# A change to a kernel

A Trainium2 kernel in Tile. Each change is traced through the code before it is run; then its result is given, and at the end why.

## The inputs

From the reference program:

~~~python
D_MODEL = 1024
BATCH = 1
SEQ = 512
DEPTH = 1
N_MEM = 256
N_BRANCH = 4
W_BRANCH = D_MODEL // 2
POOL_WINDOWS = (2, 4, 8, 16)
POOL_GROUP = W_BRANCH // len(POOL_WINDOWS)
DIL_GROUPS = ((128, 1), (512, 4), (2048, 16))
ATT_HEADS = 8
ATT_HEAD_DIM = W_BRANCH // ATT_HEADS
SSM_GROUP = 16
SSM_GROUPS = W_BRANCH // SSM_GROUP
SSM_STATE = 64
SGU_CHUNK = 128
SGU_GROUPS = 4
SGU_GROUP_DIM = W_BRANCH // SGU_GROUPS
X_HEADS = 4
X_HEAD_DIM = 128
D_FF = 4 * D_MODEL
REL_BUCKETS = 32
REL_MAX_DIST = 2048
EPS = 1e-6
NEG_INF = -1e30
N_ATT_COLS = 3 * len(DIL_GROUPS) * W_BRANCH
OFF_POOL = 0
OFF_ATT = OFF_POOL + W_BRANCH
OFF_SSM = OFF_ATT + N_ATT_COLS
OFF_SGU = OFF_SSM + W_BRANCH
OFF_GATE = OFF_SGU + 2 * W_BRANCH
IN_WIDTH = OFF_GATE + N_BRANCH * D_MODEL
kernel_name = 'hybrid_gated_parallel_mixer_block'
~~~

The reference program's inputs, by name, type and shape:

~~~text
x: float32 [1, 512, 1024]
mem: float32 [1, 256, 1024]
rel_bias: float32 [32, 24]
g_mix_pre: float32 [1, 1024]
g_mix_post: float32 [1, 1024]
w_in: float32 [1, 1024, 10752]
gate_b: float32 [1, 4, 1024]
pool_w: float32 [1, 4, 128, 128]
pool_scale: float32 [1, 512]
a_re: float32 [1, 32, 64]
a_im: float32 [1, 32, 64]
log_dt: float32 [1, 32]
b_re: float32 [1, 32, 64, 16]
b_im: float32 [1, 32, 64, 16]
c_re: float32 [1, 32, 16, 64]
c_im: float32 [1, 32, 16, 64]
d_skip: float32 [1, 512]
w_glu: float32 [1, 512, 512]
b_glu: float32 [1, 512]
sgu_ln_g: float32 [1, 512]
sgu_ln_b: float32 [1, 512]
w_s: float32 [1, 4, 128, 128]
b_s: float32 [1, 4, 128]
w_up: float32 [1, 4, 512, 1024]
w_out: float32 [1, 1024, 1024]
g_x_pre: float32 [1, 1024]
g_x_post: float32 [1, 1024]
g_mem: float32 [1, 1024]
w_cq: float32 [1, 1024, 512]
w_ckv: float32 [1, 1024, 1024]
w_co: float32 [1, 512, 1024]
g_ff_pre: float32 [1, 1024]
g_ff_post: float32 [1, 1024]
w_ff1: float32 [1, 1024, 4096]
w_ff2: float32 [1, 4096, 1024]
~~~

## The kernel

This version passes the check below. Parts that the changes do not touch are left out, as marked.

~~~python
from contextlib import ExitStack
import numpy as np
import concourse.bass as bass
import concourse.tile as tile
from concourse import mybir
from concourse._compat import with_exitstack
F32 = mybir.dt.float32
F32R = mybir.dt.float32r
AF = mybir.ActivationFunctionType
ALU = mybir.AluOpType
P = 128
T = 512
D = 1024
EPS = 1e-6
NEG = -1e30
HEADS = 8
NPAIR = 4
NST = 16
NPRE = 5
DILS = (1, 4, 16)
BANDS = (128, 128, 32)
OFF_POOL = 0
OFF_Q = 512
OFF_K = OFF_Q + 1536
OFF_V = OFF_K + 1536
OFF_SSM = 5120
OFF_SGU = OFF_SSM + 512
OFF_GATE = OFF_SGU + 1024
V_GMIX, V_GMEM, V_GATEB, V_POOLS, V_DSK, V_BGLU, V_ARE, V_AIM, V_LDT = 0, 8, 16, 48, 52, 56, 60, 76, 92
NV = 108
R_MIXPOST, R_XPRE, R_XPOST, R_FFPRE, R_FFPOST, R_LN, R_BS = range(7)
C_ID, C_TRI, C_CNT, C_SEL = 0, 128, 256, 320
NC_ = 320 + 512
INV2PI = float(np.float32(1.0 / (2.0 * np.pi)))
MAGIC = float(np.float32(1.5 * 2.0 ** 23))
# ... lines 36 to 38 left out
PI_LIM = float(np.float32(3.1415925))
HALF_PI = float(np.float32(np.pi / 2))
def chunk_order():
    o = [("L", "w_in", OFF_SSM), ("L", "w_in", OFF_SSM + 128), ("L", "w_in", OFF_POOL + 384), ("L", "w_in", OFF_POOL + 256)]
    o += [("L", "w_in", OFF_POOL + 128), ("L", "w_in", OFF_POOL)]
    o += [("R", "w_in", k, OFF_SGU + 512) for k in range(4)]
    o += [("L", "w_in", OFF_SGU + 128 * c) for c in range(4)]
    def gates(b):
        r = []
        for cp in range(4):
            r += [("L", "w_in", OFF_GATE + b * D + 128 * c) for c in (2 * cp, 2 * cp + 1)]
            r += [("U", "w_up", b, cp)]
        return r
    o += gates(0)
    o += [("L", "w_in", OFF_SSM + 256), ("L", "w_in", OFF_SSM + 384)]
    o += gates(3)
    for g in range(3):
        o += [("R", "w_in", k, OFF_V + 512 * g) for k in range(4)]
    for hp in range(NPAIR):
        for g in range(3):
            o += [("L", "w_in", OFF_Q + 512 * g + 128 * hp), ("L", "w_in", OFF_K + 512 * g + 128 * hp)]
    o += [("U", "w_glu", 0, cp) for cp in range(2)]
    o += gates(2)
    o += gates(1)
    early = [("P", "w_ff1", 128 * c) for c in range(NPRE)]
    for h in range(2):
        for k in range(4):
            o += [("R", "w_out", k, 512 * h)]
            if (h, k) in ((0, 1), (0, 2), (0, 3)):
                o += [early.pop(0)]
    o += [("L", "w_ckv", 128 * c) for c in range(4)]
    for k in range(4):
        o += [("R", "w_ckv", k, 512)]
    for c in range(4):
        o += [("L", "w_cq", 128 * c)]
        if c in (1, 3):
            o += [early.pop(0)]
    o += [("R", "w_co", k, 512 * h) for k in range(2) for h in range(2)]
    o += [("L", "w_ff1", 128 * c) for c in range(NPRE, 32)]
    o += [("R", "w_ff2", k, 512 * h) for h in range(2) for k in range(16)]
    return o
def host_chunk(w, d):
    if d[0] in "LP":
        return w[:, d[2]:d[2] + 128].reshape(8, 128, 128).transpose(1, 0, 2)
    if d[0] == "U":
        return w[d[2]][:, d[3] * 256:d[3] * 256 + 256].reshape(4, 128, 2, 128).transpose(1, 2, 0, 3)
    return w[d[2] * 256:d[2] * 256 + 256, d[3]:d[3] + 512].reshape(2, 128, 512).transpose(1, 0, 2)
@with_exitstack
def body(ctx: ExitStack, tc: tile.TileContext, xT, xn, memT, wch, vec, rows, cst, biasT, poolw, wsT, bst, cbd, out):
    nc = tc.nc
    ctx.enter_context(tc.manual_schedule())
    order = chunk_order()
    NGEN = 52
    NBIG = 12
    WB = [NBIG // 2]
    RB = 3
    LA = 3
    PER = 8
    NWARM = 12
    con = ctx.enter_context(tc.tile_pool(name="con", bufs=1))
    wraw = ctx.enter_context(tc.tile_pool(name="wraw", bufs=RB))
    whl = ctx.enter_context(tc.tile_pool(name="whl", bufs=NBIG))
    hp_ = ctx.enter_context(tc.tile_pool(name="hp", bufs=1))
    gen = ctx.enter_context(tc.tile_pool(name="gen", bufs=NGEN))
    sm = ctx.enter_context(tc.tile_pool(name="sm", bufs=24))
    ps = ctx.enter_context(tc.tile_pool(name="ps", bufs=8, space=bass.MemoryType.PSUM))
    act, dve, pool, pe, sp = nc.scalar, nc.vector, nc.gpsimd, nc.tensor, nc.sync
    def G(name, dt=F32, shape=None):
        return gen.tile(shape or [P, 512], dt, name=name, tag="g")
    def S(name, n=16, dt=F32):
        return sm.tile([P, n], dt, name=name, tag="s")
    def bank(name):
        return ps.tile([P, 512], F32, name=name, tag="b")
    def f32(a):
        return a.bitcast(F32)
    def acopy(o, i, scale=1.0):
        act.activation(out=o, in_=i, func=AF.Copy, scale=scale)
    def lo_of(lo, hi, src, scale=1.0):
        if isinstance(scale, float) and scale == 1.0:
            dve.tensor_sub(out=lo, in0=src, in1=f32(hi))
        else:
            dve.scalar_tensor_tensor(out=lo, in0=src, scalar=scale, in1=f32(hi), op0=ALU.mult, op1=ALU.subtract)
    fore, back = [], []
    def tick(ahead=True):
        if ahead:
            pump()
        for q in (fore, back):
            for g in list(q):
                if next(g, "end") == "end":
                    q.remove(g)
    def later(g):
        fore.append(g)
    def now(g):
        if next(g, "end") != "end":
            fore.append(g)
    def finish(g):
        while g in fore or g in back:
            tick()
    def drain():
        while fore:
            tick()
    def split(hi, lo, src, scale=1.0):
        acopy(hi, src, scale)
        yield
        lo_of(lo, hi, src, scale)
        yield
    raws, queue, pre, at = [], [], [], [0, 0, 0, 0]
    def fetch(parts=1):
        raw = wraw.tile([P, 1024], F32, name="wr", tag="wr")
        for i in range(parts):
            c = slice(1024 * i // parts, 1024 * (i + 1) // parts)
            sp.dma_start(out=raw[:, c], in_=wch[at[0]][:, c])
        raws.append(raw)
        at[0] += 1
    def issue(parts=1):
        raw = raws.pop(0)
        if order[at[1]][0] == "P":
            pre.append([])
            for i in range(2):
                c = slice(512 * i, 512 * i + 512)
                hi, lo = G("ph", F32R), G("pl", F32R)
                acopy(hi, raw[:, c])
                dve.tensor_sub(out=lo, in0=raw[:, c], in1=f32(hi))
                pre[-1].append((hi, lo))
            at[1] += 1
            return
        hi = whl.tile([P, 1024], F32R, name="wh", tag="w")
        lo = whl.tile([P, 1024], F32R, name="wl", tag="w")
        for i in range(parts):
            c = slice(1024 * i // parts, 1024 * (i + 1) // parts)
            acopy(hi[:, c], raw[:, c])
            dve.tensor_sub(out=lo[:, c], in0=raw[:, c], in1=f32(hi[:, c]))
        queue.append((hi, lo))
        at[1] += 1
    def pump():
        if at[1] < len(order) and (order[at[1]][0] == "P" or len(queue) < min(LA, WB[0] - at[3])):
            while len(raws) < 1:
                fetch()
            issue()
        while at[0] < min(len(order), at[1] + RB - 1):
            fetch()
    def chunk(*d, keep=0):
        while order[at[2]][0] == "P":
            at[2] += 1
        assert order[at[2]] == d, (order[at[2]], d)
        at[2] += 1
        at[3] = keep
        while not queue:
            pump()
        at[3] = keep + 1
        hi, lo = queue.pop(0)
        v, n = {"L": ("p (k c) -> p k c", {"k": 8}), "U": ("p (c k m) -> p c k m", {"c": 2, "k": 4}),
                "R": ("p (k c) -> p k c", {"k": 2})}[d[0]]
        return hi.rearrange(v, **n), lo.rearrange(v, **n)
    def mm3(o, lh, ll, rh, rl, start, stop):
        pe.matmul(out=o, lhsT=lh, rhs=rh, start=start, stop=False)
        pe.matmul(out=o, lhsT=lh, rhs=rl, start=False, stop=False)
        pe.matmul(out=o, lhsT=ll, rhs=rh, start=False, stop=stop)
    def proj(d, ah, al, n=T):
        wh, wl = chunk(*d)
        b = bank("pj")
        for k in range(8):
            mm3(b[:, :n], wh[:, k], wl[:, k], ah(k), al(k), k == 0, k == 7)
            if k == 3 and n == T:
                tick()
        tick()
        return b
    ct = con.tile([P, NC_], F32, name="ct")
    vt = con.tile([P, NV], F32, name="vt")
    ident = ct[:, C_ID:C_ID + 128]
    ones = con.tile([P, P], F32, name="ones")
    mhalf = con.tile([P, 16], F32, name="mhalf")
    mone = con.tile([P, 16], F32, name="mone")
    econ = con.tile([P, 16], F32, name="econ")
    rs0 = con.tile([P, 4], F32, name="rs0")
    selr = con.tile([16, 512], F32R, name="selr")
    gbh = con.tile([P, 32], F32, name="gbh")
    bgh = con.tile([P, 4], F32, name="bgh")
    hh = hp_.tile([P, 8, T], F32R, name="hh", tag="hh")
    hl = hp_.tile([P, 8, T], F32R, name="hl", tag="hl")
    def kth(t):
        return lambda k: t[:, k]
    def gx(k):
        return vt[:, V_GMIX + k:V_GMIX + k + 1]
    xk = [G("xk") for k in range(8)]
    xh = [G("xh", F32R) for k in range(8)]
    xl = [G("xl", F32R) for k in range(8)]
    PIECES = (slice(0, 256), slice(256, 512), slice(512, 1024))
    pair = [wraw.tile([P, 1024], F32, name="wr", tag="wr") for _ in range(2)]
    sp.dma_start(out=vt, in_=vec)
    for n, c in enumerate(PIECES):
        for j in range(2):
            sp.dma_start(out=pair[j][:, c], in_=wch[j][:, c])
            sp.dma_start(out=xk[2 * n + j], in_=xT[:, 2 * n + j])
    for k in (6, 7):
        sp.dma_start(out=xk[k], in_=xT[:, k])
    at[0] = 2
    fetch()
    sp.dma_start(out=ct, in_=cst)
    dve.memset(ones, 1.0)
    dve.memset(mhalf, -0.5)
    dve.memset(mone, -1.0)
    dve.memset(econ, float(np.float32(np.e)))
    acopy(rs0, ones[:, 0:4])
    wu = bank("wu")
    for _ in range(NWARM):
        pe.matmul(out=wu[:, 0:P], lhsT=ones, rhs=ones, start=True, stop=True)
    def xsplit(k):
        acopy(xh[k], xk[k], gx(k))
        lo_of(xl[k], xh[k], xk[k], gx(k))
    pair_hl = [[whl.tile([P, 1024], F32R, name=n, tag="w") for n in ("wh", "wl")] for _ in range(2)]
    for n, c in enumerate(PIECES):
        for j in range(2):
            hi, lo = pair_hl[j]
            acopy(hi[:, c], pair[j][:, c])
            xsplit(2 * n + j)
            dve.tensor_sub(out=lo[:, c], in0=pair[j][:, c], in1=f32(hi[:, c]))
    for k in (6, 7):
        xsplit(k)
    at[1] = at[2] = 2
    def rstd(o, ss, n, scale):
        v = S("var")
        dve.tensor_scalar(out=v[:, :n], in0=ss, scalar1=scale, scalar2=EPS, op0=ALU.mult, op1=ALU.add)
        pool.tensor_tensor(out=o, in0=v[:, :n], in1=mhalf[:, :n], op=ALU.pow)
    def rstd1(o, ms, e):
        v = S("var")
        pool.tensor_scalar(out=v[:, 0:1], in0=ms, scalar1=e, scalar2=None, op0=ALU.add)
        pool.tensor_tensor(out=o, in0=v[:, 0:1], in1=mhalf[:, 0:1], op=ALU.pow)
    def sums(b, acc, nt):
        for i in range(nt):
            pe.matmul(out=b[:, i:i + 1], lhsT=acc[:, i * P:(i + 1) * P], rhs=ones[:, 0:1], start=True, stop=True)
    def spread(b, nt, rs):
        rstd(rs[:, :nt], b[:, :nt], nt, 1.0 / D)
        dg = G("dg")
        for i in range(nt):
            dve.tensor_scalar(out=dg[:, i * P:(i + 1) * P], in0=ident, scalar1=rs[:, i:i + 1], scalar2=None, op0=ALU.mult)
        return dg
    def spread_mm(r, dg, nt):
        for i in range(nt):
            pe.matmul(out=r[:, i * P:(i + 1) * P], lhsT=ones, rhs=dg[:, i * P:(i + 1) * P], start=True, stop=True)
    mag = con.tile([P, NST], F32, name="mag")
    Mc = con.tile([P, NST, 9], F32, name="Mc")
    Ms = con.tile([P, NST, 9], F32, name="Ms")
    Cp = [G(f"Cp{i}", F32, [P, 8, 2, 32]) for i in range(2)]
    EC = G("EC", F32, [P, NST, 32])
    ES = G("ES", F32, [P, NST, 32])
    def ts(o, a, s1, op0, s2=None, op1=None):
        if s2 is None:
            pool.tensor_scalar(out=o, in0=a, scalar1=s1, scalar2=None, op0=op0)
        else:
            pool.tensor_scalar(out=o, in0=a, scalar1=s1, scalar2=s2, op0=op0, op1=op1)
    def tt(o, a, b, op):
        pool.tensor_tensor(out=o, in0=a, in1=b, op=op)
    MUL, ADD, SUB = ALU.mult, ALU.add, ALU.subtract
    seeded = []
    def ssm_params():
        wk = G("wk", F32, [P, 32, 16])
        ids = iter(range(32))
        def N():
            return wk[:, next(ids)]
        are, aim, ldt = (vt[:, c:c + 16] for c in (V_ARE, V_AIM, V_LDT))
        lre, dt, a, th = N(), N(), N(), N()
# ... lines 301 to 321 left out
        tt(ab, ab, kf, ADD)
        act.activation(out=Ms.rearrange("p j l -> p (j l)"), in_=ang, func=AF.Sin)
        act.activation(out=Mc.rearrange("p j l -> p (j l)"), in_=ab, func=AF.Sin)
        act.activation(out=hs, in_=hs, func=AF.Sin)
        yield
        pool.memset(EC[:, :, 0:1], 1.0)
        pool.memset(ES[:, :, 0:1], 0.0)
        tmp = G("stmp", F32, [P, NST, 32])
        for lv in range(5):
# ... lines 331 to 340 left out
            if lv > 1:
                yield
        seeded.append(True)
        yield
        tt(mag, econ, a, ALU.pow)
# ... lines 346 to 379 left out
        for _ in range(26):
# ... lines 381 to 394 left out
    u_t, ust, gy = {}, {}, {}
    def ssm_u(i, b, r=None, wait=0):
        u = G("u")
        if r is None:
# ... lines 399 to 402 left out
        for _ in range(wait):
# ... lines 404 to 418 left out
    def ssm_tile(j):
        i, q = divmod(j, 4)
        raw = G("braw", F32, [96, 2, 128])
        sp.dma_start(out=raw, in_=bst[:, j])
# ... lines 423 to 426 left out
        bs = G("bs", F32R, [96, 2, 128])
# ... lines 428 to 441 left out
        br, bi = bank("br"), bank("bi")
        U = ust.pop(j)
# ... lines 444 to 447 left out
        dve.tensor_mul(out=a, in0=br, in1=C)
        dve.tensor_mul(out=d_, in0=br, in1=Sn)
        yield
        dve.tensor_mul(out=b_, in0=bi, in1=Sn)
        dve.tensor_mul(out=c_, in0=bi, in1=C)
        yield
        dve.tensor_add(out=a, in0=a, in1=b_)
# ... lines 455 to 475 left out
        yield
        while len(seeded) < 2:
            yield
        y = bank("y")
# ... lines 480 to 489 left out
        g = G(f"gy{i}")
        act.activation(out=g, in_=t, func=AF.Gelu_apprx_tanh)
        gy[i] = g
        yield
    def ssm():
        live, wait = [], 10
        j = 0
        while j < NST or live:
            if j < NST and wait <= 0 and j in ust and seeded:
                live.append(ssm_tile(j))
                j += 1
                wait = PER
            wait -= 1
            for g in list(live):
                if next(g, "end") == "end":
                    live.remove(g)
            yield
    def branch():
        return [G(f"bh{k}", F32R) for k in range(4)], [G(f"bl{k}", F32R) for k in range(4)]
# ... lines 509 to 514 left out
        for _ in range(wait):
            yield
        cur, sh = s0, 1
        while sh < w:
            nx = G("p1")
            dve.tensor_add(out=nx[:, sh:], in0=cur[:, sh:], in1=cur[:, :T - sh])
            acopy(nx[:, :sh], cur[:, :sh])
            cur, sh = nx, sh * 2
            yield
        p = G("pp")
        dve.scalar_tensor_tensor(out=p, in0=cur, scalar=1.0 / w, in1=s0, op0=MUL, op1=SUB)
        dve.tensor_mul(out=cur[:, :16], in0=cur[:, :16], in1=ct[:, C_CNT + 16 * g:C_CNT + 16 * g + 16])
        yield
        dve.tensor_sub(out=p[:, :16], in0=cur[:, :16], in1=s0[:, :16])
        for _ in range(6):
            yield
        o = bank("po")
        pe.matmul(out=o, lhsT=pw[:, g], rhs=p, start=True, stop=True)
        yield
        yield from split(pa[0][g], pa[1][g], o, vt[:, V_POOLS + g:V_POOLS + g + 1])
    def first_pair():
        bs = [bank(f"f{j}") for j in range(2)]
        for k in range(8):
            for j in range(2):
                hi, lo = (t[:, P * k:P * k + P] for t in pair_hl[j])
                mm3(bs[j], hi, lo, xh[k], xl[k], k == 0, k == 7)
        return bs
    def first(i):
        wh, wl = chunk(*order[i])
        b = bank(f"f{i}")
        for k in range(8):
            mm3(b, wh[:, k], wl[:, k], xh[k], xl[k], k == 0, k == 7)
            if k == 3:
                tick()
        tick()
        return b
    def start():
        acc = [G("acc"), G("acc")]
        for k in range(8):
            sq = acc[k] if k < 2 else G("sq")
            act.activation(out=sq, in_=xk[k], func=AF.Square)
            if k > 1:
                dve.tensor_add(out=acc[k % 2], in0=acc[k % 2], in1=sq)
            if k == 3:
                issue()
        dve.tensor_add(out=acc[0], in0=acc[0], in1=acc[1])
        next(params)
        yield
        yield
        yield
        sb = bank("ssq")
        sums(sb, acc[0], 4)
        dg = spread(sb, 4, rs0)
        back.append(params)
        yield
        yield
        r = bank("rb")
        spread_mm(r, dg, 4)
        R = G("R")
        acopy(R, r)
        yield
        hk = {}
        def h_(k):
            hk[k] = G("hk")
            dve.scalar_tensor_tensor(out=hk[k], in0=xk[k], scalar=gx(k), in1=R, op0=MUL, op1=MUL)
            acopy(hh[:, k], hk[k])
        def l_(k):
            lo_of(hl[:, k], hh[:, k], hk.pop(k))
        now(ssm_u(0, fb[0], R))
        h_(0)
        yield
        now(ssm_u(1, fb[1], R, 14))
        h_(1)
        l_(0)
        back.append(ssm())
        acopy(selr, ct[0:16, C_SEL:C_SEL + 512])
        yield
        for k in range(2, 9):
            if k < 8:
                h_(k)
            l_(k - 1)
            if 2 <= k < 6:
                while fb[k] is None:
                    yield
                pg.append(pool_group(5 - k, fb[k], R, k * 2))
                now(pg[-1])
            yield
    pg = []
    params = ssm_params()
    next(params)
    st_gen = start()
    fb = [None] * 6
    fb[0], fb[1] = first_pair()
    next(st_gen)
    sp.dma_start(out=pw, in_=poolw)
    back.append(st_gen)
    for i in range(2, 6):
        fb[i] = first(i)
    dve.tensor_scalar(out=gbh, in0=vt[:, V_GATEB:V_GATEB + 32], scalar1=0.5, scalar2=None, op0=MUL)
    dve.tensor_scalar(out=bgh, in0=vt[:, V_BGLU:V_BGLU + 4], scalar1=0.5, scalar2=None, op0=MUL)
    def row(r, n=D, off=0):
        t = [G("row") for _ in range(n // 512)]
        for i, x in enumerate(t):
            sp.dma_start(out=x, in_=rows[r, off + 512 * i:off + 512 * i + 512].partition_broadcast(P))
        return t
    ln = row(R_LN)
    bs_row = row(R_BS, 512)[0]
    wsm = G("wsm", F32, [P, 4, 128])
    sp.dma_start(out=wsm, in_=wsT)
    vf = {}
    def seg(a, i):
        return lambda k: a[:, k, P * i:P * i + P]
    def xseg(a, i):
        return lambda k: a[k][:, P * i:P * i + P]
    def stride4(a, r):
        return lambda k: a[:, k].rearrange("p (l r) -> p r l", r=4)[:, r]
    def natural(descs, cols, sink):
        banks, n = [None] * len(cols), len(descs)
        for c, d in enumerate(descs):
            wh, wl = chunk(*d)
            for i, (ah, al) in enumerate(cols):
                if c == 0:
                    banks[i] = bank("nat")
                for kk in range(2):
                    k = 2 * c + kk
                    mm3(banks[i], ah(k), al(k), wh[:, kk], wl[:, kk], k == 0, k == 2 * n - 1)
                if i % 2 == 1:
                    tick()
                if c == n - 1:
                    later(sink(i, banks[i]))
    def sgu_v(i, b):
        v = G(f"vf{i}")
        act.activation(out=v, in_=b, func=AF.Gelu_apprx_tanh, scale=rs0[:, i:i + 1])
        yield
        st, mv, rs = S("st"), S("mv"), S("rs")
# ... lines 650 to 657 left out
        yield
    natural([("R", "w_in", k, OFF_SGU + 512) for k in range(4)], [(xseg(xh, i), xseg(xl, i)) for i in range(4)], sgu_v)
    finish(st_gen)
    tri = ct[:, C_TRI:C_TRI + 128]
    dve.tensor_mul(out=wsm, in0=wsm, in1=tri.unsqueeze(1).to_broadcast([P, 4, 128]))
    da = branch()
    def sgu_u(c, b):
        ug = G("ug")
        act.activation(out=ug, in_=b, func=AF.Gelu_apprx_tanh)
        yield
        while len(vf) < 4:
            yield
        for _ in range(8 + 3 * c):
            yield
        sv = bank("sv")
        for i in range(4):
            pe.matmul(out=sv[:, P * i:P * i + P], lhsT=vf[i][:, P * c:P * c + P], rhs=wsm[:, c], start=True, stop=True)
        yield
        t = G("svt")
        dve.tensor_add(out=t.rearrange("p (n t) -> p n t", n=4), in0=sv.rearrange("p (n t) -> p n t", n=4),
                       in1=bs_row[:, P * c:P * c + P].unsqueeze(1).to_broadcast([P, 4, P]))
        yield
        dve.tensor_mul(out=t, in0=t, in1=ug)
        yield
        yield from split(da[0][c], da[1][c], t)
    for c in range(4):
        later(sgu_u(c, proj(("L", "w_in", OFF_SGU + 128 * c), kth(hh), kth(hl))))
    merged = {}
    def gates(bi, br, last=None):
        bh, bl = br
        for cp in range(4):
            gt = {}
            def gate(c, b):
                gt[c] = G("gt")
                act.activation(out=gt[c], in_=b, func=AF.Tanh, scale=0.5, bias=gbh[:, 8 * bi + c:8 * bi + c + 1])
                yield
            def up(c, b, gt):
                if c not in merged:
                    merged[c] = G(f"mg{c}")
                    dve.scalar_tensor_tensor(out=merged[c], in0=gt[c], scalar=1.0, in1=b, op0=ADD, op1=MUL)
                    yield
                    return
                dve.scalar_tensor_tensor(out=gt[c], in0=gt[c], scalar=1.0, in1=b, op0=ADD, op1=MUL)
                yield
                dve.tensor_add(out=merged[c], in0=merged[c], in1=gt[c])
                yield
                if last:
                    yield from last(c)
            for c in (2 * cp, 2 * cp + 1):
                later(gate(c, proj(("L", "w_in", OFF_GATE + bi * D + 128 * c), kth(hh), kth(hl))))
            wh, wl = chunk("U", "w_up", bi, cp)
            for cc in range(2):
                b = bank("up")
                for k in range(4):
                    mm3(b, wh[:, cc, k], wl[:, cc, k], bh[k], bl[k], k == 0, k == 3)
                tick()
                later(up(2 * cp + cc, b, gt))
    for g in pg:
        finish(g)
    gates(0, pa)
    for i in (2, 3):
        later(ssm_u(i, proj(("L", "w_in", OFF_SSM + 128 * i), kth(hh), kth(hl))))
    gates(3, da)
    WB[0] = NBIG // 2 - 3
    V = {}
    for g in range(3):
        def sink(i, b, g=g):
            if i % 2 == 0:
                t = whl.tile([P, 1024], F32, name=f"V{g}{i}", tag="w")
                V[g, i], V[g, i + 1] = t[:, 0:512], t[:, 512:1024]
            acopy(V[g, i], b)
            yield
        natural([("R", "w_in", k, OFF_V + 512 * g) for k in range(4)],
                [(seg(hh, i), seg(hl, i)) if g == 0 else (stride4(hh, i), stride4(hl, i)) for i in range(4)], sink)
    att, stats, sums_ = {}, [], {}
    def attention(hp, q, k, bias):
        if hp % 2 == 0:
            stats.append((S("stA", 32), S("stB", 32)))
        stA, stB = stats[hp // 2]
        units = [(h, i) for i in range(4) for h in range(2)]
        Lt, Pt, PTb, PTt = {}, {}, {}, {}
        o_ = {}
        def qk(i):
            lo = 0 if i else 128
            s = slice(P * i, P * i + P)
            for h in range(2):
                Lt[2 * i + h] = bank("L")
            for g in range(3):
                for h in range(2):
                    e = slice(64 * h, 64 * h + 64)
                    L = Lt[2 * i + h]
                    if g == 0:
                        ks = slice(P * (i - 1) + lo, P * (i - 1) + lo + 256)
                        for n, (a, b) in enumerate(((0, 0), (0, 1), (1, 0))):
                            pe.matmul(out=L[:, lo:lo + 256], lhsT=q[0][a][e, s], rhs=k[0][b][e, ks], start=n == 0, stop=n == 2)
                    else:
                        pe.matmul(out=L[:, 128 + 128 * g:256 + 128 * g], lhsT=q[g][e, s], rhs=k[g][e, s], start=True, stop=True)
        def parts(u):
            h, i = units[u]
            for st, sl in ((stA, slice(0 if i else 128, 256)), (stB, slice(256, 512))):
                c = 8 * i + 4 * (hp % 2) + h
                yield sl, st[:, c:c + 1], st[:, c + 2:c + 3]
        def mx(u):
            L, Pm = Lt.pop(u), G("Pm")
            Pt[u] = Pm
            for sl, nm, _ in parts(u):
                dve.tensor_tensor_reduce(out=Pm[:, sl], in0=L[:, sl], in1=bias[units[u][0]][:, sl], scale=-1.0, scalar=1e38,
                                         op0=ADD, op1=ALU.min, accum_out=nm)
        def ex(u):
            Pm = Pt[u]
            for sl, nm, s in parts(u):
                act.activation(out=Pm[:, sl], in_=Pm[:, sl], func=AF.Exp, scale=-1.0, bias=nm, accum_out=s)
        def tr(u):
            Pm = Pt.pop(u)
            b = PTb[u] = bank("PT")
            for s in range(0 if units[u][1] else 128, 512, 128):
                pe.transpose(out=b[:, s:s + 128], in_=Pm[:, s:s + 128], identity=ident)
        def ev(u):
            lo = 0 if units[u][1] else 128
            b, o = PTb.pop(u), G("PTs")
            PTt[u] = o
            if u % 2:
                dve.tensor_copy(out=o[:, lo:], in_=b[:, lo:])
            else:
                acopy(o[:, lo:], b[:, lo:])
        def pv(i):
            if i == 0:
# ... lines 785 to 787 left out
            for n, (O, v) in enumerate((("A", (0, i - 1)), ("A", (0, i)), ("B", (1, i)), ("B", (2, i)))):
                if n == 0 and i == 0:
                    continue
                for h in range(2):
# ... lines 792 to 810 left out
    def join(hp, stA, stB):
# ... lines 812 to 824 left out
        A = stA.rearrange("p (n k c) -> p n k c", k=2, c=2)
        B = Bs.rearrange("p (n k c) -> p n k c", k=2, c=2)
# ... lines 827 to 835 left out
        yield
        act.activation(out=e, in_=e, func=AF.Exp)
        tt(z3[:, 0], e4[:, :, 0], A[:, :, 1], MUL)
        tt(z3[:, 1], e4[:, :, 1], B[:, :, 1], MUL)
# ... lines 840 to 856 left out
        yield
        wr = G("wr", F32R, [16, 512])
        acopy(wr, x3[0:16])
        yield
        for n in range(2):
            oAs, oBs = sums_.pop(hp + n)
            rA, rB = bank("rA"), bank("rB")
            pe.matmul(out=rA, lhsT=selr[:, 256 * n:256 * n + 128], rhs=wr, start=True, stop=True)
            pe.matmul(out=rB, lhsT=selr[:, 256 * n + 128:256 * n + 256], rhs=wr, start=True, stop=True)
            yield
            dve.tensor_mul(out=oAs, in0=oAs, in1=rA)
# ... lines 868 to 872 left out
    def qk_in(o, n, b, g, sc):
        if g == 0:
            o[n] = G("qh", F32R), G("ql", F32R)
            yield from split(*o[n], b, sc)
            return
        t = G("qk")
        o[n] = t
        acopy(t.rearrange("c (r p) -> c p r", r=4), b.rearrange("c (p r) -> c p r", r=4), sc)
        yield
    for hp in range(NPAIR):
        q, k = {}, {}
        for g in range(3):
            for o, off, sc in ((q, OFF_Q, 0.125), (k, OFF_K, 1.0)):
                later(qk_in(o, g, proj(("L", "w_in", off + 512 * g + 128 * hp), kth(hh), kth(hl)), g, sc))
        def run(hp=hp, q=q, k=k):
            bias = []
            for h in range(2):
                t = G("bias")
                sp.dma_start(out=t, in_=biasT[2 * hp + h])
                bias.append(t)
            yield
            yield
            yield from attention(hp, q, k, bias)
        back.append(run())
    while len(gy) < 4:
        tick()
    ga = branch()
    for i in range(4):
        later(split(ga[0][i], ga[1][i], gy[i]))
    tick()
    tick()
    ca = branch()
    def glu(c, b):
        t = G("gl")
        act.activation(out=t, in_=b, func=AF.Tanh, scale=0.5, bias=bgh[:, c:c + 1])
        yield
        dve.scalar_tensor_tensor(out=t, in0=t, scalar=1.0, in1=gy[c], op0=ADD, op1=MUL)
        yield
        yield from split(ca[0][c], ca[1][c], t, 0.5)
    for cp in range(2):
        wh, wl = chunk("U", "w_glu", 0, cp)
        for cc in range(2):
            b = bank("glu")
            for k in range(4):
                mm3(b, wh[:, cc, k], wl[:, cc, k], ga[0][k], ga[1][k], k == 0, k == 3)
            tick()
            later(glu(2 * cp + cc, b))
    gates(2, ca)
    while back:
        tick()
    WB[0] = NBIG // 2
    ba = branch()
    for i in range(4):
        later(split(ba[0][i], ba[1][i], att[i]))
    tick()
    tick()
    mh = [G(f"mh{k}", F32R, [P, 2, 256]) for k in range(4)]
    ml = [G(f"ml{k}", F32R, [P, 2, 256]) for k in range(4)]
    def memk(t):
        return lambda k: t[k // 2][:, k % 2]
    def memseg(t, i):
        return lambda k: t[k // 2][:, k % 2, P * i:P * i + P]
    def mem_norm():
        mk = []
        for kp in range(4):
            t = G("mk", F32, [P, 2, 256])
            sp.dma_start(out=t, in_=memT[:, 2 * kp:2 * kp + 2])
            mk.append(t)
        yield
        sqs = []
        for kp in range(4):
            sq = G("msq", F32, [P, 2, 256])
            act.activation(out=sq, in_=mk[kp], func=AF.Square)
            sqs.append(sq)
            if kp % 2:
                yield
# ... lines 949 to 963 left out
        R = G("R")
# ... lines 965 to 975 left out
    mem_gen = mem_norm()
    back.append(mem_gen)
    mgh = [G(f"mgh{c}", F32R) for c in range(8)]
    mgl = [G(f"mgl{c}", F32R) for c in range(8)]
    gates(1, ba, lambda c: split(mgh[c], mgl[c], merged[c], 0.5))
    x_t = {}
    for i in range(4):
        for h in range(2):
            t = G(f"x{i}{h}")
            sp.dma_start(out=t, in_=xn[:, i, 512 * h:512 * h + 512])
            x_t[i, h] = t
    yg, ssd = {}, {}
    RD = float(D) ** -0.5
    def half_ms(s, h, t):
        act.activation(out=G("sqj"), in_=t, func=AF.Square, scale=RD, accum_out=s[:, h:h + 1])
        if h == 0:
            ts(s[:, 2:3], s[:, 0:1], EPS, ADD)
    def half0(i, b, g_post):
        ssd[i] = S("ss")
        yg[i] = G("yg")
        half_ms(ssd[i], 0, b)
        dve.tensor_mul(out=yg[i], in0=b, in1=g_post[0])
        yield
    def norm1(i, b, g_post):
        s, rs = ssd[i], S("rs")
        half_ms(s, 1, b)
        y1 = G("yg1")
        dve.tensor_mul(out=y1, in0=b, in1=g_post[1])
        rstd1(rs[:, 0:1], s[:, 1:2], s[:, 2:3])
        yield
        for h, y in enumerate((yg.pop(i), y1)):
            dve.scalar_tensor_tensor(out=x_t[i, h], in0=y, scalar=rs[:, 0:1], in1=x_t[i, h], op0=MUL, op1=ADD)
    def next_h(i, b, g_post, g_pre, th, tl, slack):
# ... lines 1009 to 1020 left out
        for _ in range(slack):
            yield
        bs = []
        for h in range(2):
            b = bank("ht")
            for k in range(4):
                pe.transpose(out=b[:, P * k:P * k + P], in_=hn[h][:, P * k:P * k + P], identity=ident)
            bs.append(b.rearrange("p (k t) -> p k t", k=4))
        yield
        sl = [(slice(None), slice(4 * h, 4 * h + 4), slice(P * i, P * i + P)) for h in range(2)]
        for h in range(2):
            acopy(th[sl[h]], bs[h])
        for h in range(2):
            dve.tensor_sub(out=tl[sl[h]], in0=bs[h], in1=f32(th[sl[h]]))
        yield
    h2h = hp_.tile([P, 8, T], F32R, name="h2h", tag="hh")
    h2l = hp_.tile([P, 8, T], F32R, name="h2l", tag="hl")
    gpost, gpre = row(R_MIXPOST), row(R_XPRE)
    def lk(t, i):
        return lambda k: t[k][:, P * i:P * i + P]
    natural([("R", "w_out", k, 0) for k in range(4)], [(lk(mgh, i), lk(mgl, i)) for i in range(4)], lambda i, b: half0(i, b, gpost))
    ng, nb = [], [None] * 4
    def out_mm(i, c, w):
        if c == 0:
            nb[i] = bank("nat")
        for kk in range(2):
            k = 2 * c + kk
            mm3(nb[i], lk(mgh, i)(k), lk(mgl, i)(k), w[0][:, kk], w[1][:, kk], k == 0, k == 7)
# ... lines 1049 to 1055 left out
    for i in range(4):
        for c in range(2):
            out_mm(i, 2 + c, held[c])
        tick()
        ng.append(next_h(i, nb[i], gpost, gpre, h2h, h2l, 2))
        now(ng[i])
    kT = [G(f"kT{c}", F32R, [P, 2, 256]) for c in range(4)]
    def kT_in(c, b):
        yield from split(kT[c][:, 0], kT[c][:, 1], b[:, :256])
    finish(mem_gen)
    for c in range(4):
        later(kT_in(c, proj(("L", "w_ckv", 128 * c), memk(mh), memk(ml), 256)))
    vm = {}
    def vm_in(i, b):
        vm[i] = G(f"vh{i}", F32R), G(f"vl{i}", F32R)
        yield from split(*vm[i], b)
# ... lines 1072 to 1074 left out
    def cross(c, s, b):
# ... lines 1076 to 1081 left out
        L = bank("cL")
# ... lines 1083 to 1086 left out
        dve.tensor_reduce(out=st[:, 0:2], in_=L.rearrange("p (i m) -> p i m", i=2), axis=mybir.AxisListType.X, op=ALU.max)
        dve.tensor_scalar(out=st[:, 2:4], in0=st[:, 0:2], scalar1=-xsc, scalar2=None, op0=MUL)
        yield
        Pm = G("cP")
        sl = [slice(256 * ii, 256 * ii + 256) for ii in range(2)]
        for ii in range(2):
            act.activation(out=Pm[:, sl[ii]], in_=L[:, sl[ii]], func=AF.Exp, scale=xsc, bias=st[:, 2 + ii:3 + ii],
                           accum_out=st[:, 4 + ii:5 + ii])
        yield
        dve.reciprocal(out=st[:, 6:8], in_=st[:, 4:6])
        for ii in range(2):
            dve.tensor_scalar(out=Pm[:, sl[ii]], in0=Pm[:, sl[ii]], scalar1=st[:, 6 + ii:7 + ii], scalar2=None, op0=MUL)
        yield
        tb = bank("cT")
        for m in range(2):
            for ii in range(2):
                pe.transpose(out=tb[:, 256 * m + P * ii:256 * m + P * ii + P], in_=Pm[:, 256 * ii + P * m:256 * ii + P * m + P],
                             identity=ident)
        yield
        ph, pl = G("cph", F32R), G("cpl", F32R)
        acopy(ph, tb)
        lo_of(pl, ph, tb)
        yield
        o = bank("co")
        for m in range(2):
            vh, vl = (t[:, P * c:P * c + P] for t in vm[m])
            ms = slice(256 * m, 256 * m + 256)
            mm3(o[:, 0:256], vh, vl, ph[:, ms], pl[:, ms], m == 0, m == 1)
        yield
        hs = slice(256 * s, 256 * s + 256)
        acopy(och[c][:, hs], o[:, 0:256])
        lo_of(ocl[c][:, hs], och[c][:, hs], o[:, 0:256])
        yield
    cg = {}
    for cp in range(2):
        held = [chunk("L", "w_cq", 256 * cp + 128 * c, keep=c) for c in range(2)]
        for s in range(2):
            finish(ng[2 * s])
            finish(ng[2 * s + 1])
            for cc in range(2):
                c = 2 * cp + cc
                wh, wl = held[cc]
                b = bank("pj")
                hs = slice(256 * s, 256 * s + 256)
                for k in range(8):
                    mm3(b[:, 0:256], wh[:, k], wl[:, k], h2h[:, k, hs], h2l[:, k, hs], k == 0, k == 7)
                tick()
                cg[c, s] = cross(c, s, b)
                later(cg[c, s])
    h3h = hp_.tile([P, 8, T], F32R, name="h3h", tag="hh")
    h3l = hp_.tile([P, 8, T], F32R, name="h3l", tag="hl")
# ... lines 1138 to 1140 left out
    for s in range(2):
        bb = {}
        for kp in range(2):
# ... lines 1144 to 1147 left out
            for i in (2 * s, 2 * s + 1):
                for h in range(2):
                    if kp == 0:
                        bb[i, h] = bank("nat")
                    wh, wl = held[2 * kp + h]
                    for kk in range(2):
                        k = 2 * kp + kk
                        mm3(bb[i, h], lk(och, i)(k), lk(ocl, i)(k), wh[:, kk], wl[:, kk], k == 0, k == 3)
                    tick(h == 1)
                if kp:
                    now(half0(i, bb[i, 0], gpost))
                    ng.append(next_h(i, bb[i, 1], gpost, gpre, h3h, h3l, 3))
                    now(ng[i])
    NF = 4
    f, fsp = {}, {}
    def ff_in(c, b):
        r, t = G("fr"), G(f"f{c}")
        act.activation(out=r, in_=b, func=AF.Relu)
        yield
        dve.tensor_mul(out=t, in0=r, in1=b)
        yield
        if c < NF:
            fsp[c] = G(f"fh{c}", F32R), G(f"fl{c}", F32R)
            yield from split(*fsp[c], t)
        else:
            f[c] = t
    hb = [bank("pj") for c in range(NPRE)]
    for s in (slice(0, 256), slice(256, 512)):
        for i in range(s.start // P, s.stop // P):
            finish(ng[i])
        for c in range(NPRE):
            for k in range(8):
                wh, wl = (w[:, P * (k % 4):P * (k % 4) + P] for w in pre[c][k // 4])
                mm3(hb[c][:, s], wh, wl, h3h[:, k, s], h3l[:, k, s], k == 0, k == 7)
                if k % 4 == 3:
                    tick(k == 7)
            if s.start:
                later(ff_in(c, hb[c]))
    for c in range(NPRE, 32):
        later(ff_in(c, proj(("L", "w_ff1", 128 * c), kth(h3h), kth(h3l))))
    gpost = row(R_FFPOST)
    fh = hp_.tile([P, 8, T], F32R, name="fh", tag="hh")
    fl = hp_.tile([P, 8, T], F32R, name="fl", tag="hl")
    drain()
    done_ = [0]
    def ring(upto):
        while done_[0] < min(64, 2 * upto):
            k = done_[0]
            if k % 32 >= NF:
                acopy(fh[:, k % 8], f[k % 32])
                lo_of(fl[:, k % 8], fh[:, k % 8], f[k % 32])
            done_[0] += 1
    def fk(n, k, i):
        t = fsp[k][n] if k < NF else (fh, fl)[n][:, k % 8]
        return t[:, P * i:P * i + P]
# ... lines 1203 to 1225 left out
        for _ in norm1(i, banks[i], gpost):
# ... lines 1227 to 1229 left out
def _buckets(n):
    exact = 16
    nf = np.maximum(n, 1).astype(np.float32)
    large = exact + (np.log(nf / exact) / np.log(2048 / exact) * (32 - exact)).astype(np.int32)
    large = np.minimum(large, 31)
    return np.where(n < exact, n, large).astype(np.int32)
# ... lines 1236 to 1242 left out
    wch = np.empty((len(order), P, 1024), f32)
    for i, d in enumerate(order):
        wch[i] = host_chunk(w[d[1]], d).reshape(P, 1024)
    def cols(v):
        return v.reshape(-1, P).T
# ... lines 1248 to 1266 left out
    bias = np.empty((HEADS, P, 512), f32)
# ... lines 1268 to 1293 left out
def kernel(**inputs):
# ... lines 1295 to 1299 left out
    for k, v in arrays.items():
        feed["in_" + k] = v
        args[k] = nc.dram_tensor("in_" + k, v.shape, F32, kind="ExternalInput").ap()
    out = nc.dram_tensor("out_0_dram", (T, D), F32, kind="ExternalOutput").ap()
# ... lines 1304 to 1308 left out
~~~

## The check

Each version is built for the chip and then run in the instruction-level simulator with its race detector on. The run must end, and the outputs must be finite and agree with the reference within bounds. A version can fail by a data race, a semaphore race, a deadlock, NaN or inf, wrong values, a read of memory that it has not written, or a refusal by the build. The simulator fills memory that was never written with NaN and refuses most reads of bytes that still belong to an earlier tile. Tile gives a tile its slot at its first write; tiles of one tag take their slots in the order in which the code first writes them, while other ready work may be reordered; a deadlock over slots is found when the kernel is built. The race detector takes semaphore waits and drains, with what follows from them, as order. Queue order serves between TensorE's matmuls and transposes, except in the row-tile case below; on another engine it does not order a compute instruction's write after an earlier compute instruction's read, whatever the distance. It also counts as data races, when nothing orders them, two engines on one PSUM bank and 32-partition quadrant, reads included; two matmuls from different row tiles of one tiling mode into one bank and quadrant; and two Pool instructions in which different Q7 cores both read or both write the same 16 partitions, the cores being counted from each operand's start partition. A wait on an engine's compute instruction covers its earlier compute instructions. Most reads of SBUF or PSUM bytes last written under another tensor's name are refused, padding included.

## Change 1, to the kernel above

~~~diff
--- before.py
+++ after.py
@@ -57,8 +57,8 @@
     for hp in range(NPAIR):
         for g in range(3):
             o += [("L", "w_in", OFF_Q + 512 * g + 128 * hp), ("L", "w_in", OFF_K + 512 * g + 128 * hp)]
-    o += [("U", "w_glu", 0, cp) for cp in range(2)]
-    o += gates(2)
+    ahead = gates(2)
+    o += ahead[:2] + [("U", "w_glu", 0, cp) for cp in range(2)] + ahead[2:]
     o += gates(1)
     early = [("P", "w_ff1", 128 * c) for c in range(NPRE)]
     for h in range(2):
@@ -71,7 +71,7 @@
         o += [("R", "w_ckv", k, 512)]
     for c in range(4):
         o += [("L", "w_cq", 128 * c)]
-        if c in (1, 3):
+        if c in (1, 2):
             o += [early.pop(0)]
     o += [("R", "w_co", k, 512 * h) for k in range(2) for h in range(2)]
     o += [("L", "w_ff1", 128 * c) for c in range(NPRE, 32)]
@@ -224,16 +224,19 @@
     xh = [G("xh", F32R) for k in range(8)]
     xl = [G("xl", F32R) for k in range(8)]
     PIECES = (slice(0, 256), slice(256, 512), slice(512, 1024))
-    pair = [wraw.tile([P, 1024], F32, name="wr", tag="wr") for _ in range(2)]
+    four = [[t[:, c] for c in PIECES] for t in (wraw.tile([P, 1024], F32, name="wr", tag="wr") for _ in range(3))]
+    g0, g1 = G("wr0"), G("wr1")
+    four.append([g0[:, 0:256], g0[:, 256:512], g1])
     sp.dma_start(out=vt, in_=vec)
     for n, c in enumerate(PIECES):
-        for j in range(2):
-            sp.dma_start(out=pair[j][:, c], in_=wch[j][:, c])
-            sp.dma_start(out=xk[2 * n + j], in_=xT[:, 2 * n + j])
-    for k in (6, 7):
-        sp.dma_start(out=xk[k], in_=xT[:, k])
-    at[0] = 2
-    fetch()
+        ks = (2 * n, 2 * n + 1) if n < 2 else (4, 5, 6, 7)
+        for j in range(4):
+            if j % 2 and j // 2 < len(ks):
+                sp.dma_start(out=xk[ks[j // 2]], in_=xT[:, ks[j // 2]])
+            sp.dma_start(out=four[j][n], in_=wch[j][:, c])
+        for k in ks[2:]:
+            sp.dma_start(out=xk[k], in_=xT[:, k])
+    at[0] = 4
     sp.dma_start(out=ct, in_=cst)
     dve.memset(ones, 1.0)
     dve.memset(mhalf, -0.5)
@@ -246,16 +249,18 @@
     def xsplit(k):
         acopy(xh[k], xk[k], gx(k))
         lo_of(xl[k], xh[k], xk[k], gx(k))
-    pair_hl = [[whl.tile([P, 1024], F32R, name=n, tag="w") for n in ("wh", "wl")] for _ in range(2)]
+    four_hl = [[whl.tile([P, 1024], F32R, name=n, tag="w") for n in ("wh", "wl")] for _ in range(4)]
     for n, c in enumerate(PIECES):
-        for j in range(2):
-            hi, lo = pair_hl[j]
-            acopy(hi[:, c], pair[j][:, c])
-            xsplit(2 * n + j)
-            dve.tensor_sub(out=lo[:, c], in0=pair[j][:, c], in1=f32(hi[:, c]))
-    for k in (6, 7):
-        xsplit(k)
-    at[1] = at[2] = 2
+        ks = (2 * n, 2 * n + 1) if n < 2 else (4, 5, 6, 7)
+        for j in range(4):
+            hi, lo = four_hl[j]
+            acopy(hi[:, c], four[j][n])
+            if j % 2 == 0 and j // 2 < len(ks):
+                xsplit(ks[j // 2])
+            dve.tensor_sub(out=lo[:, c], in0=four[j][n], in1=f32(hi[:, c]))
+        for k in ks[2:]:
+            xsplit(k)
+    at[1] = at[2] = 4
     def rstd(o, ss, n, scale):
         v = S("var")
         dve.tensor_scalar(out=v[:, :n], in0=ss, scalar1=scale, scalar2=EPS, op0=ALU.mult, op1=ALU.add)
@@ -532,12 +537,14 @@
         pe.matmul(out=o, lhsT=pw[:, g], rhs=p, start=True, stop=True)
         yield
         yield from split(pa[0][g], pa[1][g], o, vt[:, V_POOLS + g:V_POOLS + g + 1])
-    def first_pair():
-        bs = [bank(f"f{j}") for j in range(2)]
+    def first_four(beside):
+        bs = [bank(f"f{j}") for j in range(4)]
         for k in range(8):
-            for j in range(2):
-                hi, lo = (t[:, P * k:P * k + P] for t in pair_hl[j])
+            for j in range(4):
+                hi, lo = (t[:, P * k:P * k + P] for t in four_hl[j])
                 mm3(bs[j], hi, lo, xh[k], xl[k], k == 0, k == 7)
+            if k in (5, 6):
+                next(beside)
         return bs
     def first(i):
         wh, wl = chunk(*order[i])
@@ -556,11 +563,10 @@
             if k > 1:
                 dve.tensor_add(out=acc[k % 2], in0=acc[k % 2], in1=sq)
             if k == 3:
+                fetch()
                 issue()
         dve.tensor_add(out=acc[0], in0=acc[0], in1=acc[1])
         next(params)
-        yield
-        yield
         yield
         sb = bank("ssq")
         sums(sb, acc[0], 4)
@@ -604,11 +610,11 @@
     next(params)
     st_gen = start()
     fb = [None] * 6
-    fb[0], fb[1] = first_pair()
     next(st_gen)
+    fb[:4] = first_four(st_gen)
     sp.dma_start(out=pw, in_=poolw)
     back.append(st_gen)
-    for i in range(2, 6):
+    for i in range(4, 6):
         fb[i] = first(i)
     dve.tensor_scalar(out=gbh, in0=vt[:, V_GATEB:V_GATEB + 32], scalar1=0.5, scalar2=None, op0=MUL)
     dve.tensor_scalar(out=bgh, in0=vt[:, V_BGLU:V_BGLU + 4], scalar1=0.5, scalar2=None, op0=MUL)
@@ -683,14 +689,19 @@
     for c in range(4):
         later(sgu_u(c, proj(("L", "w_in", OFF_SGU + 128 * c), kth(hh), kth(hl))))
     merged = {}
-    def gates(bi, br, last=None):
+    def gate_pair(bi, cp):
+        gt = {}
+        def gate(c, b):
+            gt[c] = G("gt")
+            act.activation(out=gt[c], in_=b, func=AF.Tanh, scale=0.5, bias=gbh[:, 8 * bi + c:8 * bi + c + 1])
+            yield
+        for c in (2 * cp, 2 * cp + 1):
+            later(gate(c, proj(("L", "w_in", OFF_GATE + bi * D + 128 * c), kth(hh), kth(hl))))
+        return gt
+    def gates(bi, br, last=None, ahead=None):
         bh, bl = br
         for cp in range(4):
-            gt = {}
-            def gate(c, b):
-                gt[c] = G("gt")
-                act.activation(out=gt[c], in_=b, func=AF.Tanh, scale=0.5, bias=gbh[:, 8 * bi + c:8 * bi + c + 1])
-                yield
+            gt = ahead if cp == 0 and ahead else gate_pair(bi, cp)
             def up(c, b, gt):
                 if c not in merged:
                     merged[c] = G(f"mg{c}")
@@ -703,8 +714,6 @@
                 yield
                 if last:
                     yield from last(c)
-            for c in (2 * cp, 2 * cp + 1):
-                later(gate(c, proj(("L", "w_in", OFF_GATE + bi * D + 128 * c), kth(hh), kth(hl))))
             wh, wl = chunk("U", "w_up", bi, cp)
             for cc in range(2):
                 b = bank("up")
@@ -894,6 +903,7 @@
             yield
             yield from attention(hp, q, k, bias)
         back.append(run())
+    ahead = gate_pair(2, 0)
     while len(gy) < 4:
         tick()
     ga = branch()
@@ -917,7 +927,7 @@
                 mm3(b, wh[:, cc, k], wl[:, cc, k], ga[0][k], ga[1][k], k == 0, k == 3)
             tick()
             later(glu(2 * cp + cc, b))
-    gates(2, ca)
+    gates(2, ca, ahead=ahead)
     while back:
         tick()
     WB[0] = NBIG // 2
@@ -1106,6 +1116,7 @@
         ph, pl = G("cph", F32R), G("cpl", F32R)
         acopy(ph, tb)
         lo_of(pl, ph, tb)
+        yield
         yield
         o = bank("co")
         for m in range(2):
~~~

### Trace

1. Hunks in order.
- `chunk_order`: two `gates(2)` L chunks move ahead of `w_glu`; the fifth "P" chunk moves from after cq3 to after cq2.
- Prologue loads: three `wr` tiles plus gen tiles `g0`, `g1` take chunks 0 to 3; `at[0] = 4`; one `fetch()` goes.
- Prologue splits: `four_hl` takes 8 `whl` tiles; `at[1] = at[2] = 4`.
- `first_four(beside)`: banks f0 to f3, and two steps of `start()` between its matmuls.
- `start()`: gains a `fetch()`, loses two yields. Driver: `next(st_gen)` first, then `first_four`, then chunks 4 and 5.
- `gate_pair` is cut out of `gates`; `ahead = gate_pair(2, 0)` runs before the wait on `gy`.
- `cross`: one more `yield` between `lo_of(pl, ph, tb)` and `bank("co")`.

2. Chunk order against consumption. `gates(2)` lists L c0, L c1, U 0, L c2 and so on. The new order is L0, L1, glu 0, glu 1, U 0, L2. The code calls `gate_pair(2, 0)` (L0, L1), then the two `chunk("U", "w_glu", 0, cp)`, then `gates(2, ca, ahead=ahead)`, which at cp=0 skips `gate_pair` and asks for U 0; cp=1 asks for L2, L3, U 1. `assert order[at[2]] == d` holds throughout. The host packs `wch` from the same order.

3. P chunks. Three pops stand in `w_out` and two in `c in (1, 2)`: five, equal to `NPRE`. `chunk` skips "P" entries and `pump` issues them whatever the queue length, so `while not queue: pump()` ends.

4. Prologue bytes. `four[3]` is `g0[:, 0:256]`, `g0[:, 256:512]`, `g1`; widths 256, 256, 512 match `PIECES`. xk at n=0: j=1 loads `ks[0]`, j=3 loads `ks[1]`; n=2 loads 4 and 5 there and 6, 7 after. `xsplit` covers 0,1; 2,3; 4,5; 6,7. Every half of every raw chunk is written by a DMA under its own name before its `acopy`. ScalarE and VectorE on SBUF are legal for all of these.

5. Can the `wr` slots lock? RB is 3, and three tiles fill them. `fetch()` in `start()` makes a fourth tile, which needs chunk 0's slot; its readers `acopy(hi[:, c], four[j][n])` and the `tensor_sub` are all written earlier and depend only on earlier DMAs. `raws` is empty before, so `issue()` pops chunk 4. In first(4) the tick pumps: fetch 5, issue 5, then `at[0] < at[1] + 2` fetches 6 and 7. Two raws are outstanding and one slot is spare; no wait points forward.

6. `whl` slots: 8 for `four_hl`, 2 for chunk 4, 2 for chunk 5, total 12 = NBIG. Chunk 6's `hi` then takes a `four_hl` slot, whose last reader is a matmul of `first_four`, emitted before any tick. No forward wait there either.

7. Does `start()` resume with missing data? `next(st_gen)` stops at its first yield, after `acc` and `next(params)`. At k=5 it resumes: `sums`, `spread`, `back.append(params)`, yield. At k=6 it reaches the second yield. `fb` is not touched before `now(ssm_u(0, fb[0], R))`, reached on tick 2 of first(4), when `fb[:4]` is filled; the slice assignment keeps the same list. Loop k=2 falls on tick 4, and fb[4] and fb[5] are guarded by `while fb[k] is None: yield`. The old code also had k=2 done at the end of first(5): eight ticks, three spent to reach `sb`, two on yields, then rb, u0, u1 and k=2 after. The state entering `natural` therefore matches, except that `params` has one tick fewer; `ssm` gates on `seeded`.

8. PE order in `first_four`. `sums` matmuls wait for `acc`, which needs ScalarE squares and VectorE adds written earlier, none of which wait on f0 to f3. They write the bank of `ssq`, not an open group's bank; the Trainium skill says a `first_mm` clears only the bank and quadrants it writes, so the four open sums keep their bits.

9. PSUM slots. First writes: wu, f0 to f3, ssq, f4, rb: eight. f5 is the ninth and can take the slot of wu, whose last access is a warm-up matmul, or that of ssq, read by `rstd` already written. The natural banks then need two of f0 to f3 read; those reads are in `ssm_u` and `pool_group`, partly left out, but reached at the same relative tick as before. Nothing printed makes a cycle.

10. gen at the prologue: 24 x tiles, `g0`, `g1`, Cp, EC, ES give 30, plus acc, sq and params' scratch. `g0` and `g1` are free once the splits are written, so they cannot hold anything up later.

11. `ahead` as an operand. `if cp == 0 and ahead` tests a dict: is it filled? `gate(c, b)` fills it on the tick after `later`. After `gate_pair` come two explicit `tick()` calls and four glu ticks, so both keys exist. `up` receives `gt` by argument, and `gt` is per call. Each tanh reads its own bank and `gbh`, written long before.

12. gen during glu. The two `gt` tiles now live beside merged (8), gy (4), ga (8), up to four `gl` and the `ca` tiles. ga's last reader is the c=3 matmul, when c=0 has had about three ticks, so only a tile or two of ca exist: about 28 against 26. The attention work advances by four ticks during the early gate pair. Attention and ssm_tile are partly left out, so the full sum cannot be formed; the printed part stays well below 52. On PSUM, `gate_pair` uses the same one-bank proj pattern as the q/k loop beside attention and ssm.

13. P5 earlier, with cq held. Suppose the queue holds cq0 and cq1 when held. Ticks in cp=0 then issue cq2, P5, cq3, co0, where before they issued cq2, cq3, P5, co0: P5 is one tick earlier. At that tick x_t 8, kT 4, vm 4 and pre 20 make 36, plus one cross in its first stage. At cp=1 `chunk` finds cq2 and cq3 queued as before.

14. The extra yield. Between `lo_of(pl, ph, tb)` and `bank("co")` no bank is held: tb's readers are written and `o` does not exist. So PSUM use does not grow. ph and pl live one tick more: one more pair in flight, 2 gen tiles. While the last crosses run: x_t 8, pre 20, rows 4, vm 4 make 36; three `cP`, six ph/pl tiles and two och tiles bring 47. Part of cross is left out, so this is an estimate, with a few slots spare under 52. When och reaches 8 the `cP` tiles are gone.

15. Data order elsewhere. Tile derives the waits for data from the tile accesses; no manual wait was removed with `first_pair`. Stale names: `pair`, `pair_hl` and `first_pair` have no printed use left.

16. Weighing. No certain fault was found. What remains is slot pressure in gen around glu and cross, partly in unprinted lines. The riskiest new access is the fourth `wr` tile in `start()`; it is closed by the split loop's `acopy(hi[:, c], four[j][n])` and `tensor_sub`, all written before it. The forecast is that the version passes, with a slot deadlock as the main alternative.

Verdict before the run: it passes the check (chance of passing: 82 in 100).

### Result

The version read memory that it had not written, or went out of bounds.

~~~text
RuntimeError: Attempt to read data for sbuf tensor bl0_4754 (id: 733) accessed memory that's potentially conflicting with
  - qk_4137 (line 107, id: 644)
  - wr_4656 (line 107, id: 713)
~~~

## Trying a fix

The message reports a read of `bl0_4754` on bytes last written as `qk_4137` and `wr_4656`, two older gen tiles. `bl0` is a low half from `branch()`, here that of `ca`. `glu` needs four ticks: tanh, multiply, then the high and low steps of `split`. After `later(glu(0, b))` only the ticks of c=1, 2 and 3 run, so `bh0` is written and `bl0` is not; c=3 gets no tick. Before, the two `proj` calls opening `gates(2, ca)` gave four ticks. `gt = ahead if cp == 0 and ahead else gate_pair(bi, cp)` skips them, and `mm3` reads `bl[0]` at once. The repair must supply four ticks after the last `glu`. Placed before `gates(2, ca, ahead=ahead)`, they leave the early gate pair in place. The printed `ga` and `ba` splits have their two ticks.

~~~diff
--- before.py
+++ after.py
@@ -928,4 +928,6 @@
             tick()
             later(glu(2 * cp + cc, b))
+    for _ in range(4):
+        tick()
     gates(2, ca, ahead=ahead)
     while back:
~~~

The fourth tick writes the low half of c=3, the last one, so all eight `ca` tiles are written before the first `w_up` matmul. The weight queue keeps its limit of two beside one held chunk, as it did during the old projections. Attention advances by four ticks more than in the failing version, which shifts gen and PSUM use in partly unprinted lines. A slot deadlock or a hidden later fault around `cross` remains possible but less likely. Chance of passing: 83 in 100.

The patched version passed the check.

The pass confirms that four ticks before `gates(2, ca, ahead=ahead)` close the read (not run on a chip). This cures the fault, since every `ca` write now precedes its matmul in the code. The early gate pair stays, and these four ticks have no projection between them. Keeping the `glu` generators and calling `finish` on each would also mend it, without a counted number. No hunk was tested alone.

## Why change 1 failed

By the check, most reads of unwritten memory, or of bytes still another tile's, are refused, and this matmul's read was. Tile takes its waits from the accesses in the order of the code and cannot hold a read for a write emitted later. Before the change, the projections at cp=0 put the writes first. By the code the result on a chip would be wrong too (not run): those matmuls would multiply stale bytes.

The trace in hindsight. Steps 11 and 12 missed the fault. Step 12 noted "c=0 has had about three ticks, so only a tile or two of ca exist", but used the count only to add up gen slots. The count is also loose: at that matmul c=0 has had two ticks, and the third, which follows it, writes `bh0` alone. The next matmuls, in `mm3(b, wh[:, cc, k], wl[:, cc, k], bh[k], bl[k], k == 0, k == 3)`, read all eight `ca` tiles. Step 11 asked whether the `gt` dict was filled and never asked the same of `br`. Setting three steps against the four that `glu` needs would have shown the gap. Step 7 has a slip of its own, without effect on the result: of the old eight ticks one, not two, goes on the yields after `sb`, since the first of them ends the third tick.

Step 15, "no manual wait was removed with `first_pair`", is true of `first_pair` but looks in the wrong place: the ticks that counted were those moved out of `gates(2, ca)`. In step 16 the main alternative, a slot deadlock, did not occur, in the failing version or in the patched version, and the access it called riskiest, the fourth `wr` tile, was not the fault.

To carry over. When a change moves work that advances generators by `tick()`, count for each later reader the steps its producers have had against the steps they need, or finish the producers first, because Tile cannot order a read after a write that the code emits later.
